# A change to a kernel

A Trainium2 kernel in raw Bass. Each change is traced through the code before it is run; then its result is given, and at the end why.

## The inputs

From the reference program:

~~~python
D_MODEL = 1024
BATCH = 1
SEQ = 1024
DEPTH = 1
DEC_BATCH = 8
DEC_SEQ = 4
PAST_LEN = 8192
PAGE_SIZE = 128
MLA_HEADS = 8
Q_RANK = 384
KV_RANK = 256
NOPE_DIM = 64
ROPE_DIM = 32
V_DIM = 64
ROPE_THETA = 10000.0
SOFTMAX_SCALE = (NOPE_DIM + ROPE_DIM) ** -0.5
Q_BLOCK = 128
RWKV_HEADS = 8
RWKV_HEAD = 64
RWKV_DIM = RWKV_HEADS * RWKV_HEAD
W_LORA = 64
A_LORA = 64
G_LORA = 128
SHIFT_DIM = 3 * RWKV_DIM + W_LORA + A_LORA + G_LORA
GN_EPS = 64e-5
IN_DIM = Q_RANK + KV_RANK + ROPE_DIM + SHIFT_DIM + 2 * D_MODEL
IN_SPLITS = (Q_RANK, Q_RANK + KV_RANK, Q_RANK + KV_RANK + ROPE_DIM, Q_RANK + KV_RANK + ROPE_DIM + SHIFT_DIM)
RWKV_SPLITS = (RWKV_DIM, 2 * RWKV_DIM, 3 * RWKV_DIM, 3 * RWKV_DIM + W_LORA, 3 * RWKV_DIM + W_LORA + A_LORA)
FFN_DIM = 2816
PLE_DIM = 256
NORM_EPS = 1e-6
kernel_name = "mla_rwkv7_gated_macaron_decode_step"
~~~

The reference program's inputs, by name, type and shape:

~~~text
x_prompt: float32 [1, 1024, 1024]
x_sample: float32 [8, 4, 1024]
p_prompt: float32 [1, 1, 1024, 256]
p_sample: float32 [1, 8, 4, 256]
cache_ckv: float32 [1, 640, 128, 256]
cache_kpe: float32 [1, 640, 128, 32]
state_wkv: float32 [1, 8, 8, 64, 64]
state_shift: float32 [1, 8, 1792]
page_table: int32 [8, 64]
ffn1_pre_g: float32 [1, 1024]
ffn1_wg: float32 [1, 1024, 2816]
ffn1_wu: float32 [1, 1024, 2816]
ffn1_wd: float32 [1, 2816, 1024]
ffn1_post_g: float32 [1, 1024]
mix_pre_g: float32 [1, 1024]
w_in: float32 [1, 1024, 4512]
q_norm_g: float32 [1, 384]
w_uq: float32 [1, 384, 768]
kv_norm_g: float32 [1, 256]
w_uk: float32 [1, 256, 8, 64]
w_uv: float32 [1, 256, 8, 64]
w_oa: float32 [1, 512, 1024]
rwkv_mu: float32 [1, 1792]
rwkv_w0: float32 [1, 512]
rwkv_w_up: float32 [1, 64, 512]
rwkv_a0: float32 [1, 512]
rwkv_a_up: float32 [1, 64, 512]
rwkv_g_up: float32 [1, 128, 512]
rwkv_k_k: float32 [1, 512]
rwkv_k_a: float32 [1, 512]
rwkv_r_k: float32 [1, 8, 64]
rwkv_ln_w: float32 [1, 512]
rwkv_ln_b: float32 [1, 512]
w_ob: float32 [1, 512, 1024]
w_out: float32 [1, 1024, 1024]
mix_post_g: float32 [1, 1024]
ffn2_pre_g: float32 [1, 1024]
ffn2_wg: float32 [1, 1024, 2816]
ffn2_wu: float32 [1, 1024, 2816]
ffn2_wd: float32 [1, 2816, 1024]
ffn2_post_g: float32 [1, 1024]
ple_pre_g: float32 [1, 1024]
w_ple_gate: float32 [1, 1024, 1024]
w_ple_proj: float32 [1, 256, 1024]
ple_post_g: float32 [1, 1024]
~~~

## The kernel

This version passes the check below. Parts that the changes do not touch are left out, as marked.

~~~python
from contextlib import ExitStack
import numpy as np
import concourse.bass as bass
from concourse import mybir
F32 = mybir.dt.float32
F32R = mybir.dt.float32r
I32 = mybir.dt.int32
ALU = mybir.AluOpType
ACT = mybir.ActivationFunctionType
AX = mybir.AxisListType
P = 128
D_MODEL, SEQ, DEC_BATCH, DEC_SEQ = 1024, 1024, 8, 4
T_DEC = DEC_BATCH * DEC_SEQ
T = SEQ + T_DEC
NTB, TB = 3, T // 3
NTILE = 9
KC = D_MODEL // P
FFN_DIM = 2816
NF = FFN_DIM // P
MLA_HEADS, Q_RANK, KV_RANK, NOPE, ROPE, V_DIM = 8, 384, 256, 64, 32, 64
QK = NOPE + ROPE
SOFTMAX_SCALE = QK ** -0.5
PAGE, N_PAGES = 128, 64
LAT = KV_RANK + ROPE
RWKV_DIM = 512
NPAIR = RWKV_DIM // P
CHUNK = 32
GN_EPS, NORM_EPS = 64e-5, 1e-6
N_RW, N_GATE = 14, 16
U_RW, U_GATE, U_CQ, U_CKV, U_KPE = 0, 14, 30, 33, 35
N_IN = 36
# ... lines 32 to 35 left out
    def enter_context(self, cm):
        got = super().enter_context(cm)
        if isinstance(got, bass.SemaphoreHandle):
            self.used.append(got.num)
        return got
# ... lines 41 to 56 left out
def wait(eng, sem, value):
    if isinstance(value, int) and value <= 0:
        return
    eng.wait_ge(sem, value)
# ... lines 61 to 66 left out
        self.env, self.chunks, self.dim = env, chunks, dim
        def sb(n, shape):
            return ctx.enter_context(nc.sbuf_tensor(f"{name}_{n}", shape, F32))
        def sem(n):
            return ctx.enter_context(nc.semaphore(f"{name}_{n}"))
# ... lines 72 to 137 left out
def ffn_phase(nc, env, name, x, g_col, wgu, wd):
    NS = NF // 2
    LOOP_FROM, LOOP_TO = 3, NS - 1
    with Phase(nc) as ctx:
        def sb(n, shape, dt=F32):
            return ctx.enter_context(nc.sbuf_tensor(f"{name}_{n}", shape, dt))
        def sem(n):
            return ctx.enter_context(nc.semaphore(f"{name}_{n}"))
# ... lines 146 to 198 left out
        def _(sp):
            def step(s, sv):
                for u in units(s):
                    wait(sp, lo_done, nth(s, u) - (1 if u == 0 and sv > 0 else 2 if sv == NS else 3))
                    src = wgu[bass.ds(s * 4 + u, 1)] if u < 4 else wd[bass.ds(s * 2 + (u - 6), 1)]
# ... lines 204 to 365 left out
    def __init__(self, nc, ctx, name, src, cols, per=1):
        self.per = per
        def sb(n, dt):
            return ctx.enter_context(nc.sbuf_tensor(f"{name}_{n}", [P, 2, cols], dt))
        def sem(n):
            return ctx.enter_context(nc.semaphore(f"{name}_{n}"))
        self.src = src
# ... lines 373 to 399 left out
def input_projection_phase(nc, env, x, g_col, w_units, proj):
    with Phase(nc) as ctx:
        def sb(n, shape, dt=F32):
            return ctx.enter_context(nc.sbuf_tensor(f"in_{n}", shape, dt))
        def sem(n):
            return ctx.enter_context(nc.semaphore(f"in_{n}"))
# ... lines 406 to 413 left out
        unit_out = sem("unit_out")
# ... lines 415 to 483 left out
def residual_phase(nc, env, name, x, g_col, coef, res, h_out):
    with Phase(nc) as ctx:
        def sem(n):
            return ctx.enter_context(nc.semaphore(f"{name}_{n}"))
        old = ctx.enter_context(nc.sbuf_tensor(f"{name}_old", [P, KC, T], F32))
# ... lines 489 to 533 left out
def merge_phase(nc, env, x, oa_dram, yb_dram, proj, w_units):
    HC, NI = KC // 2, KC // 2
    with Phase(nc) as ctx:
        def sb(n, shape, dt=F32):
            return ctx.enter_context(nc.sbuf_tensor(f"mg_{n}", shape, dt))
        def sem(n):
            return ctx.enter_context(nc.semaphore(f"mg_{n}"))
        src, gates = x, x[:, 0:4, :].rearrange("p (k a) t -> p k a t", k=2)
# ... lines 542 to 642 left out
def embedding_phase(nc, env, x, g_col, w_units, pemb):
    PC, NI = 2, KC // 2
    with Phase(nc) as ctx:
        def sb(n, shape, dt=F32):
            return ctx.enter_context(nc.sbuf_tensor(f"pl_{n}", shape, dt))
        def sem(n):
            return ctx.enter_context(nc.semaphore(f"pl_{n}"))
# ... lines 650 to 706 left out
        def _(pe):
            pe.wait_ge(u_lo_ready, KC)
            pe.wait_ge(p_lo_ready, 1)
            for n in range(KC):
                wu.ready(pe, n // 2, n % 2)
                for b in range(NTB):
# ... lines 713 to 715 left out
                    wu.product(pe, ps[:, m % 2, 0, 0:TB], n % 2, 0, KC, u_hi, u_lo, t)
                    wu.product(pe, ps[:, m % 2, 1, 0:TB], n % 2, KC, PC, p_hi, p_lo, t)\
                        .then_inc(wu.used, 1)
# ... lines 719 to 725 stand in the diff
    with Phase(nc) as ctx:
        def sb(n, shape, dt=F32):
            return ctx.enter_context(nc.sbuf_tensor(f"ma_{n}", shape, dt))
        def sem(n):
            return ctx.enter_context(nc.semaphore(f"ma_{n}"))
        cq, ckv, kpe = sb("cq", [P, QC, T]), sb("ckv", [P, RC, T]), sb("kpe", [P, T])
        uq, uk, uv = sb("uq", [P, QC, H * QK]), sb("uk", [P, RC, H * NOPE]), sb("uv", [P, RC, H * V_DIM])
        uk_t = sb("uk_t", [NOPE, H, KV_RANK])
        cs = sb("cs", [QK, 2, T])
        rot_w = sb("rot_w", [QK, ROPE])
        turn = sb("turn", [QK, T])
# ... lines 737 to 740 left out
        psb = ctx.enter_context(nc.psum_tensor("ma_psb", [P, NTB, 512], F32))
# ... lines 742 to 745 left out
        q_done, q_out, rot_done, turned, cosed, roped = (sem(n) for n in
# ... lines 747 to 756 left out
        def _(sp):
            sp.dma_start(cq[:, :, :], proj[U_CQ:U_CQ + QC].rearrange("c p t -> p c t")).then_inc(act_in, 16)
            sp.dma_start(ckv[:, :, :], proj[U_CKV:U_CKV + RC].rearrange("c p t -> p c t")).then_inc(act_in, 16)
            sp.dma_start(kpe[:, :], proj[U_KPE]).then_inc(act_in, 16)
            for dst, src in ((uq[:, :, :], w_uq), (uk[:, :, :], w_uk), (uv[:, :, :], w_uv),
                             (uk_t[:, :, :], w_uk_t), (cs[:, :, :], rope[0]), (rot_w[:, :], rope[1])):
                sp.dma_start(dst, src).then_inc(w_in, 16)
# ... lines 764 to 774 left out
        def _(act):
# ... lines 776 to 782 left out
            for h in range(H):
                act.wait_ge(q_done, h + 1)
                act.activation(chunks3(q_t[:, h, :]), psa[0:QK, :, 0:TB], ACT.Copy).then_inc(q_out, 1)
            for h in range(H):
                act.wait_ge(k_done, h + 1)
                act.activation(k_t[0:NOPE, h, :].rearrange("p (a t) -> p a t", a=2), psa[0:NOPE, 0:2, :],
                               ACT.Copy).then_inc(k_out, 1)
        @block.vector
        def _(dve):
# ... lines 792 to 801 left out
            dve.wait_ge(nk.sq_ready, RC)
# ... lines 803 to 806 left out
            for n in range(NR):
# ... lines 808 to 810 left out
                dve.tensor_tensor(chunks3(turn[NOPE:QK, :]), psb[NOPE:QK, :, 0:TB],
                                  chunks3(cs[NOPE:QK, 1, :]), ALU.mult).then_inc(turned, 1)
                dve.tensor_tensor(x, x, cs[NOPE:QK, 0, :], ALU.mult).then_inc(cosed, 1)
                dve.wait_ge(cosed, n + 1)
                dve.wait_ge(turned, n + 1)
                dve.tensor_tensor(x, x, turn[NOPE:QK, :], ALU.add).then_inc(roped, 1)
            dve.wait_ge(rows_done, 1)
# ... lines 818 to 831 stand in the diff
                dve.wait_ge(v_done, t + 1)
                dve.tensor_copy(v[:, t, :], psn[:, t % 2, :]).then_inc(v_out, 1)
        @block.gpsimd
        def _(pool):
            pool.wait_ge(roped, NR)
            for h in range(H):
                pool.tensor_copy(k_t[NOPE:QK, h, :], kpe[NOPE:QK, 0:SEQ]).then_inc(kpe_spread, 1)
        @block.tensor
        def _(pe):
# ... lines 841 to 847 left out
            def rotate(n):
                src = q_t[:, n, :] if n < H else kpe[0:QK, :]
                if n < H:
                    pe.wait_ge(q_out, n + 1)
                wait(pe, turned, n)
# ... lines 853 to 867 left out
            pe.wait_ge(ckv_scaled, RC)
            pe.wait_ge(q_out, H)
# ... lines 870 to 877 left out
            for c in range(RC):
                pe.transpose(psn[0:T_DEC, 0, c * P:(c + 1) * P], ckv[:, c, SEQ:], env.ident[:, :])
            pe.wait_ge(roped, NR)
# ... lines 881 to 890 stand in the diff
            for t in range(SEQ // P):
                wait(pe, v_out, t - 1)
                for c in range(RC):
                    mm = pe.matmul(psn[:, t % 2, :], ckv[:, c, t * P:(t + 1) * P], uv[:, c, :],
                                   start=(c == 0), stop=(c == RC - 1))
                mm.then_inc(v_done, 1)
def prompt_attention_phase(nc, env, q_t, k_t, v, mask, oa_dram):
    H, NB = MLA_HEADS, SEQ // P
    with Phase(nc) as ctx:
        def sb(n, shape, dt=F32):
            return ctx.enter_context(nc.sbuf_tensor(f"pa_{n}", shape, dt))
        def sem(n):
            return ctx.enter_context(nc.semaphore(f"pa_{n}"))
        diag_mask = sb("mask", [P, P])
# ... lines 905 to 909 left out
        ps_s = ctx.enter_context(nc.psum_tensor("pa_s", [P, 2, SEQ], F32))
        ps_t = ctx.enter_context(nc.psum_tensor("pa_t", [P, 2, 512], F32))
        ps_o = ctx.enter_context(nc.psum_tensor("pa_o", [P, 512], F32))
# ... lines 913 to 915 left out
        exped, t_done, t_out = sem("exped"), sem("t_done"), sem("t_out")
        pv_done, inv_done, o_out, ot_done, ot_out = (sem(n) for n in
# ... lines 918 to 934 left out
        def _(pe):
# ... lines 936 to 956 left out
            def weighted(n):
# ... lines 958 to 965 left out
            def turn_out(qb):
# ... lines 967 to 1016 left out
        def _(act):
            def exponent(n):
# ... lines 1019 to 1023 left out
                act.activation(prob[:, k, 0:(qb + 1) * P], ps_s[:, k, 0:(qb + 1) * P], ACT.Exp,
                               bias=nmax[:, k:k + 1], scale=SOFTMAX_SCALE,
                               accum_out=rsum[:, qb, h:h + 1]).then_inc(exped, 1)
            def copy_out(qb):
                act.wait_ge(ot_done, qb + 1)
                wait(act, stored[qb % 2], 16 * (qb // 2))
                act.activation(o_t[:, qb % 2, :, :], ps_ot[:, :].rearrange("p (c t) -> p c t", c=4),
                               ACT.Copy).then_inc(ot_out, 1)
            exponent(0)
            for n, (qb, h) in enumerate(items):
                if n + 1 < len(items):
                    exponent(n + 1)
                for m in range(first_group[n], last_group[n] + 1):
                    _, g, w = groups[m]
                    act.wait_ge(t_done, m + 1)
                    wait(act, pv_done, n - 1)
                    act.activation(prob_t[:, n % 2, g * 512:g * 512 + w * P], ps_t[:, m % 2, 0:w * P],
                                   ACT.Copy).then_inc(t_out, 1)
# ... lines 1042 to 1052 stand in the diff
        def sem(n):
# ... lines 1054 to 1064 stand in the diff
        o_lat = sb("o_lat", [P, RC, NB, NQ])
# ... lines 1066 to 1077 stand in the diff
            ("shifted", "exped", "sum1", "sum_all", "inv_done"))
# ... lines 1079 to 1085 stand in the diff
            body(2, 0, 1)
            with eng.Fori(1, NB // 2 - 1) as i:
                body(i * 2 + 1, 1, i * 2)
# ... lines 1089 to 1111 stand in the diff
            sp.wait_ge(head_out, 1)
            sp.dma_start(oa_dram[:, :, SEQ:], o_t[:, :, :]).then_inc(stored, 16)
# ... lines 1114 to 1147 stand in the diff
                              mask[:, :].rearrange("p (a n) -> p a n", a=1).broadcast_to([DEC_SEQ, NB, NQ]),
# ... lines 1149 to 1188 stand in the diff
                            .then_inc(sum1, 1)
                if b is not None:
                    scores_out(b, k, NG - 1)
# ... lines 1192 to 1200 stand in the diff
                        inv[:, :].rearrange("p (a n) -> p a n", a=1).broadcast_to([P, RC, NQ]),
                        ALU.mult).then_inc(o_out, 1)
            phases(dve, body)
            dve.wait_ge(head_done, 1)
            for half in range(2):
                r = slice(half * V_DIM, (half + 1) * V_DIM)
                ins = dve.tensor_copy(o_t[r, :, :], ps_s[r, half, 0:4 * T_DEC].rearrange("p (c t) -> p c t", c=4))
# ... lines 1208 to 1273 stand in the diff
                r = slice((h % 2) * V_DIM, (h % 2 + 1) * V_DIM)
                o = (h // 2) * T_DEC
                for c in range(RC):
                    mm = pe.matmul(ps_s[r, h % 2, o:o + T_DEC], uv[:, c, h * V_DIM:(h + 1) * V_DIM],
# ... lines 1278 to 1284 left out
def shift_mix(nc, dve, padded, diff, out, mu, sems, n):
# ... lines 1286 to 1294 left out
    dve.scalar_tensor_tensor(out=out[:, 0:SEQ], in0=diff[:, 0:SEQ], scalar=mu, in1=cur_p,
                             op0=ALU.mult, op1=ALU.add).then_inc(sems[1], 1)
    dve.scalar_tensor_tensor(out=o_s, in0=d_s, scalar=mu, in1=cur_s,
                             op0=ALU.mult, op1=ALU.add).then_inc(sems[1], 1)
def load_padded(sp, padded, proj, unit, shift, sem):
    tail = padded[:, SEQ + 1:].rearrange("p (b t) -> p b t", t=DEC_SEQ + 1)
    sp.dma_start(padded[:, 1:SEQ + 1], proj[U_RW + unit, :, 0:SEQ]).then_inc(sem, 16)
# ... lines 1302 to 1305 left out
def lora_phase(nc, env, lw, lg, proj, shift, mu_lora, new_shift):
    with Phase(nc) as ctx:
        def sem(n):
            return ctx.enter_context(nc.semaphore(f"lo_{n}"))
# ... lines 1310 to 1313 left out
        zeroed, loaded, diffed, mixed = sem("zeroed"), sem("loaded"), sem("diffed"), sem("mixed")
# ... lines 1315 to 1342 left out
        def sb(n, shape):
            return ctx.enter_context(nc.sbuf_tensor(f"rw_{n}", shape, F32))
# ... lines 1345 to 1350 left out
def prepare_pair_phase(nc, env, pr, p, proj, shift, params, par, lora_w, lw, lg, not_start):
    with Phase(nc) as ctx:
        def sb(n, shape=(P, T)):
            return ctx.enter_context(nc.sbuf_tensor(f"pp{p}_{n}", list(shape), F32))
        def sem(n):
            return ctx.enter_context(nc.semaphore(f"pp{p}_{n}"))
# ... lines 1357 to 1360 left out
        kk, kk2, inv = sb("kk"), sb("kk2"), sb("inv")
# ... lines 1362 to 1365 left out
        loaded, w_in, zeroed = sem("loaded"), sem("w_in"), sem("zeroed")
        diffed, mixed = sem("diffed"), sem("mixed")
        w_done, a_done, g_done, n_done = sem("w_done"), sem("a_done"), sem("g_done"), sem("n_done")
        sg_done, a_out, g_out, sq_done, n_floor, n_log, inv_done = (sem(n) for n in
# ... lines 1370 to 1483 left out
def delta_rule_phase(nc, env, pr, p, masks, state_in, wkv_prompt, wkv_sample):
    LEVELS = 4
    with Phase(nc) as ctx:
        def sb(n, shape):
            return ctx.enter_context(nc.sbuf_tensor(f"dr{p}_{n}", shape, F32))
        def sem(n):
            return ctx.enter_context(nc.semaphore(f"dr{p}_{n}"))
        GT = 3
# ... lines 1492 to 1498 left out
        trans, add = sb("trans", [P, GT, 8, P]), sb("add", [P, GT, 8, P])
# ... lines 1500 to 1524 left out
        by = {"turn": by_act, "seed": by_act, "nv": by_act, "gh": by_act}
# ... lines 1526 to 1576 left out
        def _(act):
            for n, (kind, t, a) in enumerate(jobs):
# ... lines 1579 to 1582 left out
                if kind == "turn":
# ... lines 1584 to 1586 left out
                    dst, src = tok[:, own(t), :, :], bank.rearrange("p (a n) -> p a n", a=4)
                elif kind == "seed":
                    dst, src = xx[:, own(t), 0:2, :], bank[:, 0:256].rearrange("p (a n) -> p a n", a=2)
                elif kind == "nv":
                    dst, src = nv[:, own(t), :], bank[:, 0:P]
                else:
                    dst, src = gh[:, own(t), :, :], bank[:, 0:256].rearrange("p (a n) -> p a n", a=2)
# ... lines 1594 to 1765 left out
def finish_pair_phase(nc, env, pr, p, par, yb_dram):
    with Phase(nc) as ctx:
        def sb(n):
            return ctx.enter_context(nc.sbuf_tensor(f"fp{p}_{n}", [P, T], F32))
        def sem(n):
            return ctx.enter_context(nc.semaphore(f"fp{p}_{n}"))
        sq, inv, bonus = sb("sq"), sb("inv"), sb("bonus")
# ... lines 1773 to 1801 left out
        def _(dve):
# ... lines 1803 to 1809 left out
            dve.tensor_tensor(pr.y[:, :], pr.y[:, :], inv[:, :], ALU.mult).then_inc(scaled, 1)
            dve.wait_ge(scaled, 1)
            dve.tensor_scalar(pr.y[:, :], pr.y[:, :], par[:, PAR_LNW:PAR_LNW + 1], par[:, PAR_LNB:PAR_LNB + 1],
                              ALU.mult, ALU.add).then_inc(affine, 1)
            dve.wait_ge(affine, 1)
            dve.wait_ge(bonus_done, 1)
            dve.tensor_tensor(pr.y[:, :], pr.y[:, :], bonus[:, :], ALU.add).then_inc(summed, 1)
# ... lines 1817 to 1823 left out
def load_constants(nc, copies):
    with Phase(nc) as ctx:
        constants_in = ctx.enter_context(nc.semaphore("constants_in"))
        block = ctx.enter_context(nc.Block())
        @block.sync
        def _(sp):
            for dst, src in copies:
                sp.dma_start(dst, src).then_inc(constants_in, 16)
# ... lines 1832 to 1836 left out
def build(nc, a, o):
    def scratch(name, shape):
        return nc.dram_tensor(name, shape, F32, kind="Internal").ap()
    proj = scratch("proj", [N_IN, P, T])
    h1, h2, h3 = (scratch(n, [P, KC, T]) for n in ("h1", "h2", "h3"))
    oa_dram, yb_dram = scratch("oa", [P, 4, T]), scratch("yb", [P, NPAIR, T])
    new_rows, new_cols = scratch("new_rows", [T_DEC, LAT]), scratch("new_cols", [LAT, T_DEC])
    with ExitStack() as kept:
        def sb(n, shape, ctx=kept):
            return ctx.enter_context(nc.sbuf_tensor("c_" + n, shape, F32))
# ... lines 1847 to 1852 stand in the diff
        with ExitStack() as ctx:
            x = sb("x1", [P, KC, T], ctx)
            load_constants(nc, [(env.ident[:, :], a["ident"]), (env.ones[:, :], a["ones"]),
                                (env.block_ones[:, :], a["block_ones"]), (env.eps[:, :], a["eps"]),
                                (env.gn_eps[:, :], a["gn_eps"]), (gains[:, :, :], a["gains"]),
                                (g_q[:, :], a["g_q"]), (g_kv[:, :], a["g_kv"]), (x[:, :, :], a["x"])])
            ffn_phase(nc, env, "f1", x, g["ffn1_pre_g"], a["ffn1_gu"], a["ffn1_d"])
# ... lines 1860 to 1876 stand in the diff
            seed, pair = sb("seed", [P, P], ctx), sb("pair", [P, P], ctx)
            in_chunk = sb("in_chunk", [P, P // CHUNK + DEC_BATCH], ctx)
            load_constants(nc, [(strict[:, :, :, :], a["strict"]), (level[:, :, :], a["level"]),
                                (seed[:, :], a["seed"]), (pair[:, :], a["block_ones"]),
# ... lines 1881 to 1904 left out
def _constants():
    i = np.arange(P)
    ident = np.eye(P)
    same_head = (i[:, None] // 64 == i[None, :] // 64)
    inv = (np.float32(10000.0) ** (-np.arange(0, ROPE, 2, dtype=np.float32) / np.float32(ROPE))).astype(np.float32)
# ... lines 1910 to 1912 left out
    cos_sin[NOPE:, 0], cos_sin[NOPE:, 1] = np.tile(np.cos(ang), (2, 1)), np.tile(np.sin(ang), (2, 1))
# ... lines 1914 to 1920 left out
    new_mask = np.where(np.arange(DEC_SEQ)[:, None] <= t4[None, :], 0.0, -1e30)
# ... lines 1922 to 1929 left out
        level[:, n] = ((i[:, None] // (2 * s) == i[None, :] // (2 * s)) & (i[:, None] // s % 2 == 1)
                       & (i[None, :] // s % 2 == 0))
    seed = (i[None, :] == i[:, None] + 1) & (i[:, None] % 2 == 0)
# ... lines 1933 to 1939 stand in the diff
    return {k: v.astype(np.float32) for k, v in out.items()}
def _lay_out(w):
    w = {k: np.asarray(v) for k, v in w.items()}
    one = {k: v[0] for k, v in w.items() if k not in ("x_prompt", "x_sample", "page_table")}
# ... lines 1944 to 1989 left out
    return tuple(np.ascontiguousarray(v) for v in out)
# ... lines 1991 to 2001 left out
~~~

## The check

Each version is built for the chip and then run in the instruction-level simulator with its race detector on. The run must end, and the outputs must be finite and agree with the reference within bounds. A version can fail by a data race, a semaphore race, a deadlock, NaN or inf, wrong values, a read of memory that it has not written, or a refusal by the build. The simulator fills memory that was never written with NaN and refuses most reads of bytes that still belong to an earlier tile.

## Change 1, to the kernel above

~~~diff
--- before.py
+++ after.py
@@ -719,7 +719,7 @@
                     if m == 0:
                         norm.pe_sums(pe, psn[:, 1, :])
                         norm.pe_spread(pe, nbanks)
-def mla_projection_phase(nc, env, q_t, k_t, v, q_cat, g_q, g_kv, proj, w_uq, w_uk, w_uk_t, w_uv,
+def mla_projection_phase(nc, env, q_t, k_t, v, q_lat, q_pe, g_q, g_kv, proj, w_uq, w_uk, w_uk_t, w_uv,
                          rope, ckv_out, kpe_out, new_rows, new_cols):
     QC, RC = Q_RANK // P, KV_RANK // P
     H = MLA_HEADS
@@ -818,14 +818,11 @@
             dve.tensor_copy(rows[:, 0:KV_RANK], psn[0:T_DEC, 0, 0:KV_RANK])
             dve.tensor_copy(rows[:, KV_RANK:], psn[0:T_DEC, 0, KV_RANK + NOPE:KV_RANK + QK]).then_inc(rows_out, 1)
             dve.wait_ge(lat_done, 1)
-            for c in range(3):
-                m = QK if c < 2 else NOPE
-                dve.tensor_copy(
-                    q_cat[0:m, c].rearrange("p b (h t) -> p h b t", h=H),
-                    (psb[0:m, c // 2, (c % 2) * 256:(c % 2) * 256 + 256])
-                    .rearrange("p (h b t) -> p h b t", h=H, b=DEC_BATCH))
+            for c in range(RC):
+                dve.tensor_copy(q_lat[:, c].rearrange("p b (h t) -> p h b t", h=H),
+                                psb[:, 0, c * 256:(c + 1) * 256].rearrange("p (h b t) -> p h b t", h=H, b=DEC_BATCH))
             dve.wait_ge(roped, NR)
-            dve.tensor_copy(q_cat[NOPE:QK, 2].rearrange("p b (h t) -> p h b t", h=H),
+            dve.tensor_copy(q_pe[NOPE:QK].rearrange("p b (h t) -> p h b t", h=H),
                             q_t[NOPE:QK, :, SEQ:].rearrange("p h (b t) -> p h b t", b=DEC_BATCH))\
                 .then_inc(lat_out, 1)
             for t in range(SEQ // P):
@@ -881,10 +878,9 @@
             pe.transpose(psn[0:T_DEC, 0, KV_RANK:KV_RANK + QK], kpe[0:QK, SEQ:], env.ident[0:QK, 0:QK])\
                 .then_inc(rows_done, 1)
             for h in range(H):
-                for c in range(3):
-                    m = QK if c < 2 else NOPE
-                    o = (c % 2) * 256 + h * T_DEC
-                    mm = pe.matmul(psb[0:m, c // 2, o:o + T_DEC], uk_t[:, h, c * QK:c * QK + m],
+                for c in range(RC):
+                    o = c * 256 + h * T_DEC
+                    mm = pe.matmul(psb[:, 0, o:o + T_DEC], uk_t[:, h, c * P:(c + 1) * P],
                                    q_t[0:NOPE, h, SEQ:], start=True, stop=True)
             mm.then_inc(lat_done, 1)
             pe.wait_ge(rows_out, 1)
@@ -1042,11 +1038,19 @@
                 if h == 4 and qb > 0:
                     copy_out(qb - 1)
             copy_out(NB - 1)
-def sample_attention_phase(nc, env, q_cat, cache, page_table, new_rows, new_cols, new_mask, w_uv, oa_dram):
+def sample_attention_phase(nc, env, q_lat, q_pe, cache, page_table, row_number, new_rows, new_cols, new_mask, w_uv,
+                           oa_dram):
     H, NB, NQ = MLA_HEADS, DEC_BATCH, MLA_HEADS * DEC_SEQ
     NPG, GRP = N_PAGES + 1, 16
     NG = N_PAGES // GRP
     RC = KV_RANK // P
+    QUAD = P // ROPE
+    NQD = N_PAGES // QUAD
+    UNIT = (QUAD * RC + 1) // 3
+    UPS = 3 * NQD
+    BY_SP = 7
+    PV_FROM = 6
+    PV_UPTO = [max(0, min(NQD, -(-(t - PV_FROM + 1) * NQD // (NQD - PV_FROM)))) for t in range(NQD + 1)]
     with Phase(nc) as ctx:
         def sb(n, shape, dt=F32):
             return ctx.enter_context(nc.sbuf_tensor(f"sa_{n}", shape, dt))
@@ -1054,11 +1058,17 @@
             return ctx.enter_context(nc.semaphore(f"sa_{n}"))
         def psum(n, shape):
             return ctx.enter_context(nc.psum_tensor(f"sa_{n}", shape, F32))
-        table = sb("table", [1, NB * N_PAGES], I32)
+        table, row_no = sb("table", [P, NB * N_PAGES], I32), sb("row_no", [P, 1])
+        rows_at = sb("rows_at", [P, NB * N_PAGES], I32)
+        rows_now = sb("rows_now", [P, 2, N_PAGES], I32)
+        holder = sb("holder", [1, 2, NG])
         pages = sb("pages", [P, 2, NPG, LAT])
-        mask, own_t, own_s = sb("mask", [DEC_SEQ, NQ]), sb("own_t", [QK, 3, NB, DEC_SEQ]), sb("own_s", [P, NB, NQ])
-        turned = sb("turned", [QK, 4, 3 * P])
-        q = sb("q", [QK, 2, 3, NQ])
+        mask, own_s = sb("mask", [DEC_SEQ, NQ]), sb("own_s", [P, NB, NQ])
+        own_t, own_pe = sb("own_t", [P, RC, NB, DEC_SEQ]), sb("own_pe", [ROPE, NB, DEC_SEQ])
+        turned = sb("turned", [P, 2, QUAD * RC + 1, P])
+        rotary = sb("rotary", [P, 2, P])
+        q_block = sb("q_block", [P, NB, QUAD, NQ])
+        q = sb("q", [P, 2, RC + QUAD, NQ])
         st = sb("st", [P, 2, NPG, NQ])
         row_max, top, top_diag = sb("row_max", [P, NQ]), sb("top", [NQ, 1]), sb("top_diag", [NQ, NQ])
         top_all, row_sum, inv = sb("top_all", [P, NQ]), sb("row_sum", [P, NQ]), sb("inv", [P, NQ])
@@ -1066,12 +1076,15 @@
         uv, o_t = sb("uv", [P, RC, H * V_DIM]), sb("o_t", [P, 4, T_DEC])
         ps_t, ps_s = psum("ps_t", [P, 4, 512]), psum("ps_s", [P, 2, 512])
         ps_o, ps_m = psum("ps_o", [P, 512]), psum("ps_m", [P, 512])
-        consts_in, zeroed = sem("consts_in"), sem("zeroed")
+        consts_in, zeroed, blocked = sem("consts_in"), sem("zeroed"), sem("blocked")
+        rows_at_ready, rows_now_ready = sem("rows_at_ready"), sem("rows_now_ready")
         own_done, own_out = sem("own_done"), sem("own_out")
-        page_in = [[sem(f"page_in{k}{g}") for g in range(NG)] for k in range(2)]
+        sp_pages = [[sem(f"sp_pages{k}{g}") for g in range(NG)] for k in range(2)]
+        pool_pages = env.pool_pages
         row_in = [sem("row_in0"), sem("row_in1")]
-        q_ready, turn_done, page_scored, s_out = sem("q_ready"), sem("turn_done"), sem("page_scored"), sem("s_out")
-        turn_out = [sem("turn_out_even"), sem("turn_out_odd")]
+        q_ready, turn_done, quad_scored, s_out = sem("q_ready"), sem("turn_done"), sem("quad_scored"), sem("s_out")
+        packed = sem("packed")
+        act_turned, dve_turned = sem("act_turned"), sem("dve_turned")
         max1, max1_t, max2, max_diag, max_all, max_out = (sem(n) for n in
             ("max1", "max1_t", "max2", "max_diag", "max_all", "max_out"))
         shifted, exped, sum1, sum_all, inv_done = (sem(n) for n in
@@ -1079,7 +1092,7 @@
         weighted, o_out = sem("weighted"), sem("o_out")
         head_done, head_out, stored = sem("head_done"), sem("head_out"), sem("stored")
         block = ctx.enter_context(nc.Block())
-        PAGES_SEM = GRP * 16
+        N_CONSTS = 6
         def phases(eng, body):
             body(0, 0, None)
             body(1, 1, 0)
@@ -1089,23 +1102,34 @@
                 body(i * 2 + 2, 0, i * 2 + 1)
             body(NB - 1, 1, NB - 2)
             body(None, 0, NB - 1)
+        def pages_free(eng, b, g):
+            wait(eng, weighted, b * NG + (g + 1 - 2 * NG))
+        def group_landed(eng, b, k, g):
+            for by, n in ((sp_pages, BY_SP), (pool_pages, GRP - BY_SP)):
+                if isinstance(b, int):
+                    eng.wait_ge(by[k][g], (b // 2 + 1) * n * 16)
+                else:
+                    eng.wait_ge(by[k][g], (b - k) * (n * 8) + n * 16)
         @block.sync
         def _(sp):
-            for dst, src in ((table[:, :], page_table), (mask[:, :], new_mask), (uv[:, :, :], w_uv),
-                             (own_t[:, :, :, :], new_cols)):
+            for dst, src in ((table[:, :], page_table.broadcast_to([P, NB * N_PAGES])), (row_no[:, :], row_number),
+                             (mask[:, :], new_mask), (uv[:, :, :], w_uv),
+                             (own_t[:, :, :, :], new_cols[0:RC * P].rearrange("(c p) (b t) -> p c b t", c=RC, b=NB)),
+                             (own_pe[:, :, :], new_cols[RC * P:LAT].rearrange("p (b t) -> p b t", b=NB))):
                 sp.dma_start(dst, src).then_inc(consts_in, 16)
-            sp.wait_ge(consts_in, 64)
-            sp.wait_ge(zeroed, 2)
+            sp.wait_ge(zeroed, 4)
+            for n in range(QUAD):
+                sp.dma_start(q_block[n * ROPE:(n + 1) * ROPE, :, n, :], q_pe[NOPE:QK, :, :]).then_inc(blocked, 16)
+            sp.wait_ge(consts_in, 16 * N_CONSTS)
             def sequence(b, k):
                 for g in range(NG):
-                    with sp.Fori(0, GRP) as j:
-                        page = sp.value_load(table[0:1, bass.ds(b * N_PAGES + j + g * GRP, 1)],
-                                             min_val=0, max_val=cache.shape[0] - 1)
-                        wait(sp, weighted, b - 1)
-                        sp.dma_start(pages[:, k, bass.ds(j + g * GRP, 1), :].rearrange("p a n -> p (a n)"),
-                                     cache[bass.ds(page, 1)].rearrange("a p n -> p (a n)"))\
-                            .then_inc(page_in[k][g], 16)
-                wait(sp, weighted, b - 1)
+                    mine = range((g + 1) * GRP - BY_SP, (g + 1) * GRP)
+                    numbers = [sp.value_load(table[0:1, bass.ds(b * N_PAGES + j, 1)], min_val=0,
+                                             max_val=cache.shape[0] - 1) for j in mine]
+                    pages_free(sp, b, g)
+                    for j, number in zip(mine, numbers):
+                        sp.dma_start(pages[:, k, j, :], cache[bass.ds(number, 1)].rearrange("a p n -> p (a n)"))\
+                            .then_inc(sp_pages[k][g], 16)
                 sp.dma_start(pages[0:DEC_SEQ, k, N_PAGES, :],
                              new_rows[bass.ds(b, 1)].rearrange("a t n -> t (a n)")).then_inc(row_in[k], 16)
             pairs(sp, 0, NB // 2, lambda i, k: sequence(i * 2 + k, k))
@@ -1114,34 +1138,68 @@
             sp.wait_ge(stored, 16)
         @block.gpsimd
         def _(pool):
+            pool.memset(q_block[:, :, :, :], 0.0).then_inc(zeroed, 1)
             for k in range(2):
                 pool.memset(pages[:, k, N_PAGES, :], 0.0).then_inc(zeroed, 1)
             pool.memset(own_s[:, :, :], -1e30).then_inc(zeroed, 1)
+            pool.wait_ge(rows_at_ready, 1)
+            pool.wait_ge(blocked, 16 * QUAD)
+            cache_rows = cache.rearrange("a p n -> (a p) n")
             def sequence(i, k):
                 b = i * 2 + k
-                wait(pool, page_scored, (b - 1) * N_PAGES)
-                pool.tensor_copy(q[:, k, :, :], q_cat[:, :, bass.ds(b, 1), :].rearrange("p c a n -> p c (a n)"))\
+                wait(pool, quad_scored, (b - 1) * NQD)
+                rows_b = rows_at[:, bass.ds(b * N_PAGES, N_PAGES)]
+                pool.tensor_copy(rows_now[:, k, :], rows_b).then_inc(rows_now_ready, 1)
+                pool.wait_ge(rows_now_ready, b + 1)
+                pool.tensor_copy(q[:, k, 0:RC, :], q_lat[:, :, bass.ds(b, 1), :].rearrange("p c a n -> p c (a n)"))\
                     .then_inc(q_ready, 1)
+                pool.tensor_copy(q[:, k, RC:, :], q_block[:, bass.ds(b, 1), :, :].rearrange("p a j n -> p (a j) n"))\
+                    .then_inc(q_ready, 1)
+                for g in range(NG):
+                    pages_free(pool, b, g)
+                    pool.tensor_tensor(holder[:, k, g:g + 1], env.ones[0:1, 0:1], env.ones[0:1, 0:1], ALU.mult)
+                    for j in range(g * GRP, (g + 1) * GRP - BY_SP):
+                        pool.indirect_dma_start(
+                            pages[:, k, j, :], None, cache_rows,
+                            bass.IndirectOffsetOnAxis(ap=rows_now[:, k, j:j + 1], axis=0))\
+                            .then_inc(pool_pages[k][g], 16)
             pairs(pool, 0, NB // 2, sequence)
-        def copy_turned(copy, eng, b, j):
-            eng.wait_ge(turn_done, b * N_PAGES + (j + 1))
-            wait(eng, page_scored, b * N_PAGES + (j - 3))
-            copy(turned[:, j % 4, :], ps_t[0:QK, j % 4, 0:3 * P]).then_inc(turn_out[j % 2], 1)
+        def unit_out(eng, copy, parity, b, t, out):
+            for u in range(3 * t, 3 * t + 3):
+                if u % 2 == parity:
+                    eng.wait_ge(turn_done, b * UPS + (u + 1))
+                    wait(eng, quad_scored, b * NQD + (t - 1))
+                    m = (u - 3 * t) * UNIT
+                    copy(turned[:, t % 2, m:m + UNIT, :], ps_t[:, u % 4, 0:UNIT * P]
+                         .rearrange("p (m n) -> p m n", m=UNIT)).then_inc(out, 1)
         @block.scalar
         def _(act):
+            def pack(b, k, t):
+                n = b * NQD + t
+                if t % (GRP // QUAD) == 0:
+                    group_landed(act, b, k, t // (GRP // QUAD))
+                wait(act, turn_done, n * 3 - 3)
+                act.activation(rotary[:, t % 2, :].rearrange("p (j n) -> p j n", j=QUAD),
+                               pages[:, k, t * QUAD:(t + 1) * QUAD, RC * P:LAT], ACT.Copy).then_inc(packed, 1)
             def body(b, k, old):
-                for j in range(0, N_PAGES, 2):
+                if b is not None:
+                    pack(b, k, 0)
+                for t in range(NQD):
                     if b is not None:
-                        copy_turned(lambda o, i: act.activation(o, i, ACT.Copy), act, b, j)
-                    if old is not None and j == 36:
+                        unit_out(act, lambda o, i: act.activation(o, i, ACT.Copy), 0, b, t, act_turned)
+                        if t + 1 < NQD:
+                            pack(b, k, t + 1)
+                    if old is not None and t == 3:
                         act.wait_ge(shifted, old + 1)
                         act.activation(st[:, 1 - k, :, :], st[:, 1 - k, :, :], ACT.Exp,
                                        scale=SOFTMAX_SCALE).then_inc(exped, 1)
             phases(act, body)
         @block.vector
         def _(dve):
-            dve.wait_ge(consts_in, 64)
-            dve.wait_ge(zeroed, 3)
+            dve.wait_ge(consts_in, 16 * N_CONSTS)
+            dve.tensor_scalar(rows_at[:, :], table[:, :], float(PAGE), row_no[:, 0:1], ALU.mult, ALU.add)\
+                .then_inc(rows_at_ready, 1)
+            dve.wait_ge(zeroed, 4)
             dve.wait_ge(own_done, 1)
             dve.tensor_tensor(own_s[0:DEC_SEQ, :, :],
                               ps_m[0:DEC_SEQ, 0:NB * NQ].rearrange("p (b n) -> p b n", b=NB),
@@ -1149,40 +1207,40 @@
                               ALU.add).then_inc(own_out, 1)
             dve.wait_ge(own_out, 1)
             def scores_out(b, k, g):
-                dve.wait_ge(page_scored, b * N_PAGES + (g + 1) * GRP)
+                dve.wait_ge(quad_scored, b * NQD + (g + 1) * (GRP // QUAD))
                 if g == 0:
-                    wait(dve, weighted, b - 1)
+                    wait(dve, weighted, (b - 1) * NG)
                     dve.tensor_copy(st[:, k, N_PAGES, :],
                                     own_s[:, bass.ds(b, 1), :].rearrange("p a n -> p (a n)")).then_inc(s_out, 1)
                 dve.tensor_copy(st[:, k, g * GRP:(g + 1) * GRP, :],
                                 ps_s[:, g % 2, :].rearrange("p (j n) -> p j n", j=GRP)).then_inc(s_out, 1)
             def body(b, k, old):
-                for j in range(1, N_PAGES, 2):
+                for t in range(NQD):
                     if b is not None:
-                        copy_turned(dve.tensor_copy, dve, b, j)
-                        if j % GRP == 5 and j > GRP:
-                            scores_out(b, k, j // GRP - 1)
+                        unit_out(dve, dve.tensor_copy, 1, b, t, dve_turned)
+                        if t % 4 == 1 and t > 4:
+                            scores_out(b, k, t // 4 - 1)
                     if old is None:
                         continue
                     s = st[:, 1 - k, :, :]
-                    if j == 3:
+                    if t == 0:
                         dve.wait_ge(s_out, (old + 1) * (NG + 1))
                         wait(dve, max1_t, old)
                         dve.tensor_reduce(row_max[:, :], s.rearrange("p j n -> p n j"), AX.X, ALU.max)\
                             .then_inc(max1, 1)
-                    if j == 11:
+                    if t == 1:
                         dve.wait_ge(max1_t, old + 1)
                         dve.tensor_reduce(top[:, :], ps_m[0:NQ, 0:P], AX.X, ALU.max).then_inc(max2, 1)
                         dve.wait_ge(max2, old + 1)
                         dve.tensor_scalar(top_diag[:, :], env.ident[0:NQ, 0:NQ], top[:, 0:1], None,
                                           ALU.mult).then_inc(max_diag, 1)
-                    if j == 23:
+                    if t == 2:
                         dve.wait_ge(max_all, old + 1)
                         dve.tensor_copy(top_all[:, :], ps_m[:, 128:128 + NQ]).then_inc(max_out, 1)
                         dve.wait_ge(max_out, old + 1)
                         dve.tensor_tensor(s, s, top_all[:, :].rearrange("p (a n) -> p a n", a=1)
                                           .broadcast_to([P, NPG, NQ]), ALU.subtract).then_inc(shifted, 1)
-                    if j == 45:
+                    if t == 7:
                         dve.wait_ge(exped, old + 1)
                         wait(dve, sum_all, old)
                         dve.tensor_reduce(row_sum[:, :], s.rearrange("p j n -> p n j"), AX.X, ALU.add)\
@@ -1192,9 +1250,9 @@
                 if old is not None:
                     dve.wait_ge(sum_all, old + 1)
                     wait(dve, o_out, old)
-                    dve.reciprocal(inv[:, :], ps_m[:, 256:256 + NQ]).then_inc(inv_done, 1)
+                    dve.reciprocal(inv[:, :], ps_m[:, 160:160 + NQ]).then_inc(inv_done, 1)
                     dve.wait_ge(inv_done, old + 1)
-                    dve.wait_ge(weighted, old + 1)
+                    dve.wait_ge(weighted, (old + 1) * NG)
                     dve.tensor_tensor(
                         o_lat[:, :, bass.ds(old, 1), :].rearrange("p c a n -> p c (a n)"),
                         ps_o[:, 0:RC * NQ].rearrange("p (c n) -> p c n", c=RC),
@@ -1208,66 +1266,87 @@
             ins.then_inc(head_out, 1)
         @block.tensor
         def _(pe):
-            pe.wait_ge(consts_in, 64)
+            pe.wait_ge(consts_in, 16 * N_CONSTS)
+            pe.wait_ge(blocked, 16 * QUAD)
             for b in range(NB):
-                for c in range(3):
-                    mm = pe.matmul(ps_m[0:DEC_SEQ, b * NQ:(b + 1) * NQ], own_t[:, c, b, :], q_cat[:, c, b, :],
-                                   start=(c == 0), stop=(c == 2))
+                o = ps_m[0:DEC_SEQ, b * NQ:(b + 1) * NQ]
+                for c in range(RC):
+                    pe.matmul(o, own_t[:, c, b, :], q_lat[:, c, b, :], start=(c == 0), stop=False)
+                mm = pe.matmul(o, own_pe[:, b, :], q_block[0:ROPE, b, 0, :], start=False, stop=True)
             mm.then_inc(own_done, 1)
             pe.wait_ge(own_out, 1)
-            def turn(b, k, j):
-                if j % GRP == 0:
-                    pe.wait_ge(page_in[k][j // GRP], page_count(b, k))
-                wait(pe, turn_out[j % 2], b * (N_PAGES // 2) + (j // 2 - 1))
-                for c in range(3):
-                    mm = pe.transpose(ps_t[0:QK, j % 4, c * P:(c + 1) * P], pages[:, k, j, c * QK:(c + 1) * QK],
-                                      env.ident[:, :])
-                mm.then_inc(turn_done, 1)
-            def page_count(b, k):
-                if isinstance(b, int):
-                    return (b // 2 + 1) * PAGES_SEM
-                return (b - k) * (PAGES_SEM // 2) + PAGES_SEM
-            def score(b, k, j):
-                if j == 0:
-                    pe.wait_ge(q_ready, b + 1)
-                if j % GRP == 0:
-                    g = j // GRP
+            def row_count(b, k):
+                return (b // 2 + 1) * 16 if isinstance(b, int) else (b - k) * 8 + 16
+            def turn(b, k, t):
+                if t % (GRP // QUAD) == 0:
+                    group_landed(pe, b, k, t // (GRP // QUAD))
+                for u in range(3 * t, 3 * t + 3):
+                    if u % 2 == 0:
+                        wait(pe, act_turned, b * (UPS // 2) + (u // 2 - 1))
+                    else:
+                        wait(pe, dve_turned, b * (UPS // 2) + (u - 3) // 2)
+                    for m in range(UNIT):
+                        block_no = (u - 3 * t) * UNIT + m
+                        j, c = t * QUAD + block_no // RC, block_no % RC
+                        if block_no == QUAD * RC:
+                            pe.wait_ge(packed, b * NQD + (t + 1))
+                            src = rotary[:, t % 2, :]
+                        else:
+                            src = pages[:, k, j, c * P:(c + 1) * P]
+                        mm = pe.transpose(ps_t[:, u % 4, m * P:(m + 1) * P], src, env.ident[:, :])
+                    mm.then_inc(turn_done, 1)
+            def score(b, k, t):
+                g = t // (GRP // QUAD)
+                if t == 0:
+                    pe.wait_ge(q_ready, b * 2 + 2)
+                if t % (GRP // QUAD) == 0:
                     wait(pe, s_out, b * (NG + 1) + (g - 1 + (g >= 2)))
-                pe.wait_ge(turn_out[j % 2], b * (N_PAGES // 2) + (j // 2 + 1))
-                o = (j % GRP) * NQ
-                for c in range(3):
-                    mm = pe.matmul(ps_s[:, (j // GRP) % 2, o:o + NQ], turned[:, j % 4, c * P:(c + 1) * P],
-                                   q[:, k, c, :], start=(c == 0), stop=(c == 2))
-                mm.then_inc(page_scored, 1)
+                pe.wait_ge(act_turned, b * (UPS // 2) + ((3 * t + 2) // 2 + 1))
+                pe.wait_ge(dve_turned, b * (UPS // 2) + (3 * t + 3) // 2)
+                o = (t % (GRP // QUAD)) * QUAD * NQ
+                pe.matmul(ps_s[:, g % 2, o:o + QUAD * NQ], turned[:, t % 2, QUAD * RC, :],
+                          q[:, k, RC:, :], start=True, stop=False)
+                for j in range(QUAD):
+                    for c in range(RC):
+                        mm = pe.matmul(ps_s[:, g % 2, o + j * NQ:o + (j + 1) * NQ],
+                                       turned[:, t % 2, j * RC + c, :], q[:, k, c, :],
+                                       start=False, stop=(j == QUAD - 1 and c == RC - 1))
+                mm.then_inc(quad_scored, 1)
+            def weigh(k, t):
+                js = [*range(t * QUAD, (t + 1) * QUAD)] + ([N_PAGES] if t == NQD - 1 else [])
+                for j in js:
+                    for c in range(RC):
+                        mm = pe.matmul(ps_o[:, c * NQ:(c + 1) * NQ], pages[:, k, j, c * P:(c + 1) * P],
+                                       st[:, k, j, :], start=(j == 0 and c == 0),
+                                       stop=(j == N_PAGES and c == RC - 1))
+                if t % (GRP // QUAD) == GRP // QUAD - 1:
+                    mm.then_inc(weighted, 1)
             def body(b, k, old):
-                for j in range(N_PAGES + 2):
-                    if b is not None and j < N_PAGES:
-                        turn(b, k, j)
-                    if b is not None and j >= 2:
-                        score(b, k, j - 2)
+                for t in range(NQD + 1):
+                    if b is not None and t < NQD:
+                        turn(b, k, t)
+                    if b is not None and t > 0:
+                        score(b, k, t - 1)
                     if old is None:
                         continue
-                    if j == 8:
+                    if t == 1:
                         pe.wait_ge(max1, old + 1)
                         wait(pe, o_out, old)
                         pe.transpose(ps_m[0:NQ, 0:P], row_max[:, :], env.ident[:, :]).then_inc(max1_t, 1)
-                    if j == 17:
+                    if t == 2:
                         pe.wait_ge(max_diag, old + 1)
                         pe.matmul(ps_m[:, 128:128 + NQ], env.ones[0:NQ, :], top_diag[:, :], start=True, stop=True)\
                             .then_inc(max_all, 1)
-                    if j == 56:
+                    if t == PV_FROM:
+                        pe.wait_ge(exped, old + 1)
+                        pe.wait_ge(row_in[1 - k], row_count(old, 1 - k))
+                    if t >= PV_FROM:
+                        for n in range(PV_UPTO[t - 1], PV_UPTO[t]):
+                            weigh(1 - k, n)
+                    if t == 10:
                         pe.wait_ge(sum1, old + 1)
-                        pe.matmul(ps_m[:, 256:256 + NQ], env.ones[:, :], row_sum[:, :], start=True, stop=True)\
+                        pe.matmul(ps_m[:, 160:160 + NQ], env.ones[:, :], row_sum[:, :], start=True, stop=True)\
                             .then_inc(sum_all, 1)
-                if old is not None:
-                    pe.wait_ge(row_in[1 - k], row_count(old, 1 - k))
-                    for c in range(RC):
-                        for j in range(NPG):
-                            mm = pe.matmul(ps_o[:, c * NQ:(c + 1) * NQ], pages[:, 1 - k, j, c * P:(c + 1) * P],
-                                           st[:, 1 - k, j, :], start=(j == 0), stop=(j == NPG - 1))
-                    mm.then_inc(weighted, 1)
-            def row_count(b, k):
-                return (b // 2 + 1) * 16 if isinstance(b, int) else (b - k) * 8 + 16
             phases(pe, body)
             pe.wait_ge(o_out, NB)
             for h in range(H):
@@ -1847,6 +1926,7 @@
         env = Env()
         env.ident, env.ones, env.block_ones = sb("ident", [P, P]), sb("ones", [P, P]), sb("block_ones", [P, P])
         env.eps, env.gn_eps = sb("eps", [P, 1]), sb("gn_eps", [P, 1])
+        env.pool_pages = [[kept.enter_context(nc.semaphore(f"pool_pages{k}{g}")) for g in range(4)] for k in range(2)]
         gains = sb("gains", [P, len(GAINS), KC])
         g_q, g_kv = sb("g_q", [P, 3]), sb("g_kv", [P, 2])
         g = {n: gains[:, i, :] for i, n in enumerate(GAINS)}
@@ -1860,17 +1940,16 @@
             residual_phase(nc, env, "r1", x, g["ffn1_post_g"], 0.5, a["x"], h1)
             input_projection_phase(nc, env, x, g["mix_pre_g"], a["w_in_units"], proj)
         with ExitStack() as outer:
-            q_cat = sb("q_cat", [QK, 3, DEC_BATCH, MLA_HEADS * DEC_SEQ], outer)
+            q_lat = sb("q_lat", [P, KV_RANK // P, DEC_BATCH, MLA_HEADS * DEC_SEQ], outer)
+            q_pe = sb("q_pe", [QK, DEC_BATCH, MLA_HEADS * DEC_SEQ], outer)
             with ExitStack() as ctx:
                 q_t, k_t = sb("q_t", [QK, MLA_HEADS, T], ctx), sb("k_t", [QK, MLA_HEADS, SEQ], ctx)
                 v = sb("v", [P, SEQ // P, MLA_HEADS * V_DIM], ctx)
-                mla_projection_phase(nc, env, q_t, k_t, v, q_cat, g_q, g_kv, proj, a["uq"], a["uk"], a["uk_t"],
+                mla_projection_phase(nc, env, q_t, k_t, v, q_lat, q_pe, g_q, g_kv, proj, a["uq"], a["uk"], a["uk_t"],
                                      a["uv"], (a["cos_sin"], a["rot"]), o["ckv"], o["kpe"], new_rows, new_cols)
                 prompt_attention_phase(nc, env, q_t, k_t, v, a["causal"], oa_dram)
-            sample_attention_phase(nc, env, q_cat, a["cache"], a["table"],
-                                   new_rows.rearrange("(b t) n -> b t n", b=DEC_BATCH),
-                                   new_cols.rearrange("(c p) (b t) -> p c b t", c=3, b=DEC_BATCH),
-                                   a["new_mask"], a["uv"], oa_dram)
+            sample_attention_phase(nc, env, q_lat, q_pe, a["cache"], a["table"], a["row_number"],
+                                   new_rows.rearrange("(b t) n -> b t n", b=DEC_BATCH), new_cols, a["new_mask"], a["uv"], oa_dram)
         with ExitStack() as ctx:
             lw, lg, par = sb("lw", [P, T], ctx), sb("lg", [P, T], ctx), sb("par", [P, N_PAR], ctx)
             strict, level = sb("strict", [P, 2, 4, P], ctx), sb("level", [P, 4, P], ctx)
@@ -1933,7 +2012,7 @@
     in_chunk = np.concatenate([i[:, None] // CHUNK == np.arange(P // CHUNK)[None, :],
                                i[:, None] // DEC_SEQ == np.arange(DEC_BATCH)[None, :]], 1)
     start = np.concatenate([np.arange(SEQ) % CHUNK != 0, np.arange(T_DEC) % DEC_SEQ != 0])
-    out = dict(ident=ident, ones=np.ones((P, P)), block_ones=same_head, eps=np.full((P, 1), NORM_EPS),
+    out = dict(ident=ident, row_number=i[:, None], ones=np.ones((P, P)), block_ones=same_head, eps=np.full((P, 1), NORM_EPS),
                gn_eps=np.full((P, 1), GN_EPS), cos_sin=cos_sin, rot=rot, causal=causal, new_mask=new_mask,
                strict=strict, level=level, seed=seed, in_chunk=in_chunk,
                not_start=np.broadcast_to(start[None, :], (P, T)))
~~~

### Trace

1. Hunks in order.
- MLA signature: `q_cat` becomes `q_lat`, `q_pe`.
- DVE there: copies `psb` bank 0 into `q_lat`, and the roped part of `q_t` into `q_pe[64:96]`.
- PE there: latent queries go to `psb[:, 0, c*256+h*32]`.
- Sample constants: QUAD 4, NQD 16, UNIT 3, UPS 48, BY_SP 7, `PV_UPTO`.
- Sample buffers: `rows_at`, `rows_now`, `holder`, `own_pe`, `rotary`, `q_block`; `turned` and `q` reshaped.
- Semaphores: `blocked`, `rows_*`, `packed`, `act_turned`, `dve_turned`, `sp_pages`; `pool_pages` in `env`.
- SP: six constants, four `q_block` DMAs, seven pages per group.
- Pool: memsets, row numbers, nine gathers per group.
- ACT, DVE, PE: work by quads; sums move to `ps_m[:, 160:192]`; weighing is spread over t.
- Build: allocations, `row_number`.

2. Projection. c is 0 or 1 and h 0..7, so o runs from 0 to 480 in steps of 32: 512 fp32, one bank. Each matmul has start=True, stop=True on its own columns, so clearing written-bits loses nothing. PE has waited `roped` NR before overwriting psb; DVE waits `lat_done`. `q_pe` rows 64..95 are written after `roped`; only those rows are read later (`q_pe[NOPE:QK, :, :]`). Complete.

3. Setup counts. `zeroed`: q_block 1, two pages rows, own_s, total 4; SP and DVE wait 4. `consts_in`: six DMAs, 96. `blocked`: four DMAs, 64, waited by Pool and PE. The memset precedes those DMAs through `zeroed`. `new_cols` has 288 rows: 256 to `own_t`, 32 to `own_pe`; `q_block[0:32, b, 0]` is the rotary query on matching partitions. `rows_at` is table*128+row, written after 96 and read by Pool after `rows_at_ready`; the fp32 arithmetic is exact below 2^24. Does `row_number` exist? The constants dict gains it as a [128,1] value.

4. Space per partition. pages 149760, st 16640, table+row_no+rows_at+rows_now+holder 4644, mask+own_s+own_t+own_pe 1536, turned 9216, rotary 1024, q_block 4096, q 1536, small statistics 644, o_lat 2048, uv 4096, o_t 512: 195752. With q_lat, q_pe and the constants it is roughly 200.6 KB, against about 208 KiB (212992) usable by the Trainium skill's SBUF page. PSUM stays 4+2+1+1 banks.

5. Page slots. `pages_free` waits (b-2)*4+g+1. For b=2, g=0 that is 1: group 0 of sequence 0 is weighed. For b=7, g=3 it is 24: sequences 0..5 complete. The row DMA follows g=3, so page 64 is free as well. Could ACT's pack still read the old page? PE waits `packed` before its turn, which precedes weighing. Landing counts: 7*16 and 9*16 per visit; dynamic b=3, k=1 gives 2*56+112=224 and 2*72+144=288, two visits. Both full totals, so the DMA page's warning about one semaphore shared by DMAs in flight does not bite: the next visit's increments follow `weighted`, which follows both waiters.

6. Pool indices. Is `rows_now[:, k]` overwritten while an earlier gather uses it? The wait is quad_scored >= (b-1)*16: b-2 is fully scored, so its gathers landed. The copy increments `rows_now_ready` and Pool waits b+1 before issuing, so the gathers see it. The same score wait frees `q[:, k]`. `holder` is a one-element write with no reader; its rewrites come from the same Pool core and are separated by the later `rows_now_ready` wait. Operands are SBUF, legal for Pool.

7. Transposed banks. Unit u uses bank u%4. Even u=6: PE waits act_turned 2, units 0 and 2, releasing bank 2. Odd u=5: dve_turned 1, unit 1, bank 1. First odd u=1 of b=1: 24-1=23, global unit 45, the former user of bank 1. `turned[t%2]`: the copier waits quad_scored b*16+t-1, so quad t-2 is consumed; t=0 of b=1 gives 15, quad 14. Score t=0 waits even 2 and odd 1; t=15 waits even 24 and odd 24. `rotary`: pack waits 3n-3, the end of turn n-2. All these are exact.

8. Score accumulation. The first matmul covers 128 columns with start=True, K=(j,rotary), against block-diagonal `q[:, k, RC:, :]`; then 32-column products with start=False add where bits are set. The next quad's start clears bits only of finished columns, consistent with the PSUM page. The rhs is [P,4,32] while the output is [P,128]: equal counts and contiguous; how the builder treats dimension counts is not something the Trainium skill says.

9. Weighing. Only j=0, c=0 starts; c=1 at j=0 finds cleared bits and overwrites. `PV_UPTO` is 0 through t=5, then 2,4,5,7,8,10,12,13,15,16,16: every quad once, page 64 with quad 15. `weighted` rises four per sequence, and the DVE waits (old+1)*4. ps_o is not rewritten until `o_out` old, waited at t=1. Page 64's zeros reach PE through zeroed, SP, `row_in`.

10. Score banks. s_out waits, with order own, g0..g3: g=0 b*5-1 (previous g2), g=1 b*5 (previous g3), g=2 +2, g=3 +3. DVE empties g0,g1,g2 at t=5,9,13, after PE scored quads 3,7,11 at its t=4,8,12. `st` overwrite waits (b-1)*4. Good.

11. Deadlock trial, body(1,1,0). PE t=1 does turn 1 and score 0, then waits max1; DVE t=0 has copied unit 1 and reduces. DVE t=1 copies units 3 and 5, then uses max1_t; PE t=2 does turn 2 and score 1, then max_diag. DVE t=2 gets max_all and shifts; ACT t=3 exponentiates; PE t=6 waits exped; DVE t=7 sums; PE t=10 consumes sum1. PE turn 2's last unit needs pack 2, issued after ACT's unit 4, whose turn 1 is done. Middle body(4,0,3) has the same shape; body(None,0,7) skips turns and scores but keeps every chain link. No cycle.

12. ps_m. Max 0:128, spread 128:160, sum 160:192 are disjoint and written only after the DVE's previous read (max_diag, sum1, `o_out`), so there is no bank collision.

13. SP value loads. Seven page numbers are live per group; the table is waited through 96. Register allocation, `pairs` and Phase teardown are not printed, so no failure can be based on them. `pool_pages` is held for the whole kernel, so no later phase reuses it.

14. Weighing it: no fault follows from the printed lines. The riskiest new access is the Pool gather into `pages[:, k, j, :]` beside PE's weighing; `wait(eng, weighted, b * NG + (g + 1 - 2 * NG))` closes it. Residual doubt is with the builder on matmul shapes and registers. The forecast is a pass.

Verdict before the run: it passes the check (chance of passing: 77 in 100).

### Result

The version passed the check.

## Why change 1 passed

A near version failed with a data race:

~~~text
RaceCondition: Single-core race (core 0)
WRITE(sa_own_s) without proper synchronization with prior op READ(sa_own_s) which is Pool instruction #31, but this WRITE is only synchronized with Pool instructions through #17.
Prior Instruction I-9146 :  PL TensorCopy out=[dt.float32@sa_holder_set+1:[[8, 1], [1, 1]]] in=[dt.float32@sa_own_s_set:[[256, 1], [1, 1]]] 
Current Instruction I-10756 : DVE TensorTensor wait:S[sa_own_done]>=1 out=[dt.float32@sa_own_s_set:[[256, 4], [1, 256]]] in=[dt.float32@sa_ps_m_set:[[512, 4], [1, 256]], dt.float32@sa_mask_set:[[32, 4], [0, 8], [1, 32]]] op=AluOpType.add  update:S[sa_own_out]++1
~~~

From that version to this one (the hunks that bear on the fault; 10 others are left out):

~~~diff
--- before.py
+++ after.py
@@ -1157,5 +1158,5 @@
                 for g in range(NG):
                     pages_free(pool, b, g)
-                    pool.tensor_copy(holder[:, k, g:g + 1], own_s[0:1, bass.ds(b, 1), 0:1].rearrange("p a n -> p (a n)"))
+                    pool.tensor_tensor(holder[:, k, g:g + 1], env.ones[0:1, 0:1], env.ones[0:1, 0:1], ALU.mult)
                     for j in range(g * GRP, (g + 1) * GRP - BY_SP):
                         pool.indirect_dma_start(
~~~

The easiest place to break is the small Pool instruction ahead of each group's gathers. It runs as soon as `pages_free` allows, which for the first sequences means no wait at all, so whatever it reads must not be changing then.

In the passing version it is `pool.tensor_tensor(holder[:, k, g:g + 1], env.ones[0:1, 0:1], env.ones[0:1, 0:1], ALU.mult)`. Its inputs are a constant loaded by `load_constants` in an earlier phase, and no printed line writes it afterwards.

The near version read `own_s[0:1, bass.ds(b, 1), 0:1]` instead. The DVE writes the sum of `ps_m` and the mask into `own_s[0:DEC_SEQ, :, :]` after waiting for `zeroed` and `own_done`. `zeroed` covers only Pool's memsets, and `own_done` comes from PE. Neither follows the holder copy, and Pool never waits for `own_out`.

The message names this pair: Pool I-9146, writing `sa_holder_set+1` (k=0, g=1) and reading `sa_own_s_set`, against DVE I-10756, ordered only "through #17" while the read is #31. The deciding rule is the message's: a write must be synchronized with a prior read.

No printed line reads `holder`, so either value read would leave the results alone; on a chip this is not run.

The trace in hindsight. The forecast was right. Steps 5 to 12 recount correctly and support the pass. Step 6 came nearest to the near version's fault: it noted that `holder` has no reader and that its rewrites are ordered, but it did not ask who writes the instruction's inputs, so the replacement of `own_s` by the constant `env.ones` was never given as a reason. Step 14 named the gather as riskiest, another place. The result settles step 8's doubt about the [P,4,32] operand against 128 output columns, and step 13's about value loads, `pairs` and teardown, both resting on unseen code, for this build and simulator.

To carry over. When a change adds a dummy instruction on an engine, check the writers of its inputs as well as its output: a read whose value nobody uses still races with a later write that no wait or explicit drain orders after it.
